# A change to a kernel

A Trainium2 kernel in raw Bass. Each change is traced through the code before it is run; then its result is given, and at the end why.

## The inputs

From the reference program:

~~~python
D_MODEL = 1024
BATCH = 1
SEQ = 512
DEPTH = 1
GRID_W = 64
N_MEM = 256
HEAD_DIM = 64
NA_HEADS = 6
NA_WIDTH = NA_HEADS * HEAD_DIM
NA_WIN_ROWS = 8
NA_WIN_COLS = 16
RW_HEADS = 6
RW_WIDTH = RW_HEADS * HEAD_DIM
DECAY_LORA = 64
AAA_LORA = 64
GATE_LORA = 128
MEM_HEADS = 4
MEM_WIDTH = MEM_HEADS * HEAD_DIM
N_BRANCH = 3
N_EXPERTS = 16
EC_CAPACITY = 2
EXPERT_FF = 2 * D_MODEL
RMS_EPS = 1e-6
GN_EPS = 64e-5
IN_WIDTHS = (NA_WIDTH, NA_WIDTH, NA_WIDTH, RW_WIDTH, RW_WIDTH, RW_WIDTH, DECAY_LORA, AAA_LORA, GATE_LORA, MEM_WIDTH, D_MODEL, D_MODEL, D_MODEL)
D_IN = sum(IN_WIDTHS)
CHUNK = 64
MIX_A_WIDTH = D_MODEL // 2
MIX_B_WIDTH = D_MODEL - MIX_A_WIDTH
A_GROUPS = 8
A_GROUP_DIM = MIX_A_WIDTH // A_GROUPS
A_BLOCK = 128
B_HEADS = 8
B_HEAD_DIM = MIX_B_WIDTH // B_HEADS
B_LEFT_CHUNKS = 8
B_BAND = (B_LEFT_CHUNKS + 1) * CHUNK
REL_CLIP = 128
PEER_HEADS = 8
PEER_NKEYS = 128
PEER_EXPERTS = PEER_NKEYS * PEER_NKEYS
PEER_QDIM = 256
PEER_HALF = PEER_QDIM // 2
EPS = 1e-6
def setup_inputs(seed=0):
    out = dict(first_inputs(seed))
    for name, value in second_inputs(seed + 1).items():
        if name != "x":
            out[name + "_2"] = value
    return out
def setup_inputs(seed=0):
    import zlib
    import numpy as np
    out = dict(_drawn_inputs(seed))
    spreads = {}
    factors = {'norm_mix_g': 3.11,
     'norm_mem_g': 8.0,
     'na_rpb': 5.493,
     'rw_mu_w': 7.635,
     'rw_w2': 2.843,
     'rw_a0': 3.193,
     'rw_k_k': 27.675,
     'rw_k_a': 4.714,
     'rw_ln_g': 23.326,
     'rw_ln_b': 18.137,
     'norm_ffn_g': 3.375,
     'ln_mix_g_2': 3.97,
     'gmlp_norm_g_2': 20.282,
     'q_norm_g_2': 8.0,
     'k_norm_g_2': 8.0,
     'rel_bias_2': 24.149,
     'ln_ffn_g_2': 64.0,
     'gmlp_b_s_2': 3.545}
    for name, (base, spread) in spreads.items():
        noise = np.random.default_rng([zlib.crc32(name.encode()), seed]).standard_normal(out[name].shape)
        drawn = base * np.exp(spread * noise) if base else spread * noise
        out[name] = jnp.asarray(drawn.astype(out[name].dtype))
    for name, factor in factors.items():
        out[name] = (out[name] * factor).astype(out[name].dtype)
    return out
~~~

## The kernel

This version passes the check below. Parts that the changes do not touch are left out, as marked.

~~~python
import itertools
import math
import numpy as np
import concourse.bass as bass
from concourse import mybir
F32, F32R, I32, U32 = mybir.dt.float32, mybir.dt.float32r, mybir.dt.int32, mybir.dt.uint32
ACT, ALU, AX = mybir.ActivationFunctionType, mybir.AluOpType, mybir.AxisListType
ADD, SUB, MUL, MAX = ALU.add, ALU.subtract, ALU.mult, ALU.max
C_IDENT, C_ONES, C_M4, C_LVL, C_EYE, C_HEADS, C_SPREAD, C_SCAN, C_BD, C_IOTA, C_WM, C_EM, C_ES, C_END = (
    0, 128, 256, 512, 896, 960, 992, 1280, 1792, 1920, 2432, 2560, 2688, 2696)
(K_MIX, K_MEM, K_FFN, K_MIX2, K_FFN2, K_MU, K_MUWA, K_W0, K_A0, K_KK, K_KA, K_RK, K_LNG, K_LNB, K_QN, K_KN, K_END) = (
    0, 8, 16, 24, 32, 40, 58, 60, 66, 72, 75, 78, 81, 84, 87, 88, 89)
BASE = 16512
O_COLS, O_SMALL, O_RING, O_X, D0, O_TAIL = 2696, 2792, 2984, 9128, 13224, 36824
WORDS = 53208
NS = 3
# ... lines 17 to 26 left out
class Engine:
# ... lines 28 to 32 left out
    def wait_ge(self, *names):
        for name in names:
            if name in self.c.point:
                self.at_least(*self.c.point[name])
            else:
                assert not self.c.strict, name
# ... lines 39 to 52 left out
    def dma(self, out, in_, sem, name):
        s = self.sems[sem]
        self.c.total[sem] = self.c.total.get(sem, 0) + 16
        self.e.dma_start(out, in_).then_inc(s, 16)
        self.c.set(name, s, self.c.total[sem])
# ... lines 58 to 128 left out
        before = [(self.name, n - k)] if n >= k else list(self.first)
# ... lines 130 to 134 left out
def block_program(nc, I, O):
    def T(name, off, *shape, dt=F32):
        n = int(np.prod(shape))
        assert off + n <= WORDS, (name, off, shape)
        a = nc.alloc_sbuf_tensor_at(name, [128, n], dt, offset=BASE + 4 * off, align_bytes=4)[:, :]
        if len(shape) == 1:
            return a
        names = "abcd"[:len(shape)]
        return a.rearrange("p (" + " ".join(names) + ") -> p " + " ".join(names), **dict(zip(names, shape)))
    def A(name, off, *shape, dt=F32):
        assert D0 + off + int(np.prod(shape)) <= O_TAIL, (name, off, shape)
        return T(name, D0 + off, *shape, dt=dt)
    def L(name, off, *shape, dt=F32):
        return T(name, O_TAIL + off, *shape, dt=dt)
# ... lines 149 to 151 left out
    cons = T("cons", 0, C_END)
    ident, ones = cons[:, 0:128], cons[:, C_ONES:C_ONES + 128]
    cols = T("cols", O_COLS, K_END)
    small = T("small", O_SMALL, 192)
    ring = [T(f"ring{i}", O_RING + 2048 * i, 2048) for i in range(NS)]
    X = T("x", O_X, 4, 1024)
# ... lines 158 to 163 left out
    def sp_tile(sp, t, after):
        sp.wait_ge(*after)
        sp.dma(ring[t % NS], I["wt"][t], f"ring{t % NS}", ("tile", t))
# ... lines 167 to 176 left out
    AR = T("rw_ar", EXO, 3, 4, 256)
    P1, P2 = T("rw_p1", EXO, 3, 512), T("rw_p2", EXO + 1536, 3, 512)
    SB = [T(f"spill{i}", EXO + 3072 + 512 * i, 512) for i in range(2)]
    W2 = T("w2a2", O_X, 2, 384)
    M4s = [A("m4_0", T1o, 6, 256), T("m4_1", O_X, 6, 256)]
# ... lines 182 to 185 left out
    AToks = [A("tok_0", o_, 4, 384), T("tok_1", O_X + 1536, 4, 384)]
    SS = [A(f"state{i}", o_ + 1536 + 384 * i, 3, 64) for i in range(2)]
    Ro = 8724
    Ats, U0s = [A("at_0", Ro, 3, 128), T("at_1", O_X + 3072, 3, 128)], [A("u0_0", Ro + 768, 384), T("u0_1", O_X + 3456, 384)]
    MV, U = A("mv_a", Ro + 384, 384), A("u_a", Ro + 1152, 384)
    dst11 = [p[:, c, 1:513] for p in (pr, pk, pv) for c in range(3)] + [pw[:, 1:513], lg]
    def dv_chunk(dv, n):
        hi, lo = HB[n % 2]
        w = w8(ring[n // 2 % NS])[:, :, 128 * (n % 2):128 * (n % 2) + 128]
# ... lines 195 to 248 left out
    def sp_start(sp):
        sp.dma(cons, I["consts"], "consts", "consts")
        sp.dma(cols, I["cols"], "cols", "cols")
        sp.dma(X, I["x"].rearrange("(a p) f -> p a f", p=128), "x", "x")
        for t in range(6):
            sp_tile(sp, t, [("wlo", 2 * (t - NS) + 1)] if t >= NS else [])
# ... lines 255 to 375 left out
    def sp_filler(sp):
        for m in range(35):
            for k in range(8):
                n = 12 + m
                if k == 3 and n % 2 == 0:
                    sp_tile(sp, n // 2, [("wlo", n - 2 * NS + 1)])
# ... lines 382 to 389 left out
            sp.dma(p_dram[:, 512 * m:512 * m + 512], SB[q], f"spill{q}", ("spilled", m))
# ... lines 391 to 405 left out
        before = iter(())
# ... lines 407 to 642 left out
        b, use, before = turn.next()
# ... lines 644 to 661 left out
        b, use, before = turn.next()
# ... lines 663 to 857 left out
    def sp_rw(sp):
        fill = Filler(sp_filler(sp))
        def prep(d):
# ... lines 861 to 864 left out
            sp.dma(W2, I["w2a2"].rearrange("p (a b) -> p a b", a=2), "w2a2", ("w2a2", d))
            yield from PREP
            if d:
                sp.wait_ge(("prep", 1), ("k_new", 1))
                sp.dma(mx, I["mem"].rearrange("(a p) f -> p a f", p=128), "mem", "mem")
                sp.wait_ge(("spilled", 9), ("spilled", 10))
                sp.dma(mq, p_dram[:, 4608:5632].rearrange("p (a b) -> p a b", a=2), "mq", "mq")
# ... lines 872 to 915 left out
    def kv_operands(half, a, k):
        w = w8(ring[(MEM_T + half) % NS])
        q = slice(128 * a, 128 * a + 128)
        return (w[:, k, q], mT[:, k, :]) if half == 0 else (mT[:, k, q], w[:, k, :])
    qTn, kTn, vtn = A("na_q", 0, 3, 512), A("na_k", 1536, 3, 512), T("na_v", O_X, 4, 384)
# ... lines 921 to 924 left out
    N3, G2 = L("n_3", 0, 3, 512), T("g2", O_X + 1536, 384)
    N5, N4 = T("n_5", O_X + 1920, 512), T("n_4", O_X + 2432, 512)
# ... lines 927 to 964 left out
        ps, use, before = out_bank(("var",))
# ... lines 966 to 1138 left out
    def sp_mid(sp):
        sp.wait_ge(("y_ps", 1, 7), ("y", 1, 7))
        sp.dma(G2, I["g2"], "g2", "g2")
        sp.wait_ge(("kv_ps", 1, 1))
        sp.dma(qTn, p_dram[:, 0:1536].rearrange("p (a b) -> p a b", a=3), "na_q", "na_q")
        sp.dma(kTn, p_dram[:, 1536:3072].rearrange("p (a b) -> p a b", a=3), "na_k", "na_k")
        for c in range(3):
            sp.dma(vtn[:, :, 128 * c:128 * c + 128], p_dram[:, 3072 + 512 * c:3584 + 512 * c].rearrange("p (a b) -> p a b", a=4),
                   "na_v", "na_v")
        sp.dma(nb, I["nab"].rearrange("p (a b) -> p a b", a=6), "na_bias", "na_bias")
    def b_tile(m):
        return KV_T + m
    def ac_btile(ac, m, tile, taken, n0=0):
# ... lines 1152 to 1154 left out
        ac.act(hi, w8(ring[tile % NS]), ACT.Copy, name=(taken, "hi", m))
    def dv_btile(dv, m, tile, taken):
        hi, lo = HB2[m % 2]
        dv.wait_ge((taken, "hi", m))
        dv.tt(lo, w8(ring[tile % NS]), hi.bitcast(F32), SUB, name=(taken, "lo", m))
# ... lines 1160 to 1164 left out
    def sp_merge(sp):
# ... lines 1166 to 1169 left out
        for f2 in range(4):
# ... lines 1171 to 1174 left out
            sp.dma(sgs[f2], p_dram[:, 512 * (11 + 6 * f2):512 * (17 + 6 * f2)].rearrange("p (a b) -> p a b", a=6),
                   f"gates{f2}", ("gates", f2))
        sp.wait_ge(("mid_o_ps", "na", 2))
        sp.dma(X, I["x"].rearrange("(a p) f -> p a f", p=128), "x", "x_again")
# ... lines 1179 to 1181 left out
        sp.dma(rt, I["rt"].rearrange("p (a b) -> p a b", a=8), "router", "router")
# ... lines 1183 to 1303 left out
    slots = GA + ring + GR
# ... lines 1305 to 1310 left out
    def expert_tiles():
        for c in range(8):
            for fh in range(2):
                for nm in ("eg", "eu"):
                    for k2 in range(4):
                        for e2 in range(2):
                            yield I[nm][2 * c + e2, fh, k2]
            for f2 in range(8):
                for e2 in range(2):
                    yield I["ed"][2 * c + e2, f2]
    def sp_moe(sp):
        for n, src in enumerate(expert_tiles()):
# ... lines 1323 to 1325 left out
            elif s < 8:
                sp.wait_ge(("wo_ps", 3, 3), ("br", "lo", 7))
            elif s < 11:
# ... lines 1329 to 1331 left out
            sp.dma(slots[s], src, f"slot{s}", ("etile", n))
    def po_moe(po):
        po.signals("pool_moe")
        po.wait_ge(*[("xn1", i) for i in range(4)])
        po.dma(h_dram.rearrange("(a p) f -> p a f", p=128), XN1, "h_stored", "h_stored")
# ... lines 1337 to 1431 left out
        xt = Turn("moe_x", XBK)
        def turn_x(c):
            for k4 in range(2):
                b, use, _ = xt.next()
                dv.wait_ge(("xe_ps", c, k4))
                if c >= 2:
                    dv.wait_ge((UBK[0], c - 2, 1))
                for q in range(4):
                    k = 4 * k4 + q
                    dv.ts(XT[c % 2][:, k, :], PS[b][:, 128 * q:128 * q + 128], col(K_FFN + k), MUL, name=use if q == 3 else None)
            dv.mark(("xt", c))
        turn_x(0)
        for c in range(8):
            if c >= 2:
                dv.wait_ge(("put_ps", c - 2, 3, 1))
            dv.ts(PM[c % 2], cons[:, C_IOTA:C_IOTA + 512], ti8[:, c:c + 1], ALU.is_equal, tv8[:, c:c + 1], MUL, name=("place", c))
            for fh in range(2):
                for n in range(2):
                    a = AC[:, 1024 * fh + 512 * n:1024 * fh + 512 * n + 512]
                    dv.wait_ge((UBK[0], c, fh), ("silu", c, fh))
                    dv.tt(a, a, PS[UBK[n]], MUL, name=("gated", c, fh))
                xt.next(), xt.next()
            if c + 1 < 8:
                turn_x(c + 1)
            for i in range(4):
                for n in range(2):
                    b, use, _ = xt.next()
                    dv.wait_ge(("put_ps", c, i, n))
                    dv.tt(X[:, i, 512 * n:512 * n + 512], X[:, i, 512 * n:512 * n + 512], PS[b], ADD, name=use)
                if c == 7:
                    dv.mark(("x_block", i))
        dv.mark("x_moe")
    def ac_moe(ac):
        ac.signals("act_moe")
        ac.wait_ge("logits")
        ac.act(lgt, lgt, ACT.Exp, name="exp_r")
        xt = Turn("moe_x", XBK)
        xt.next(), xt.next()
        for c in range(8):
            for fh in range(2):
                for n in range(2):
                    ac.wait_ge((GBK[0], c, fh))
                    if c:
                        ac.wait_ge(("at_ps", c - 1, fh, 1))
                    ac.act(AC[:, 1024 * fh + 512 * n:1024 * fh + 512 * n + 512], PS[GBK[n]], ACT.Silu, name=("silu", c, fh))
                for f4 in range(2):
                    b, use, _ = xt.next()
                    f0 = 8 * fh + 4 * f4
                    ac.wait_ge(("at_ps", c, fh, f4))
                    if c:
                        ac.wait_ge(("down_ps", c - 1))
                    ac.act(AT[:, f0:f0 + 4, :], PS[b].rearrange("p (a b) -> p a b", a=4), ACT.Copy, name=use)
                    ac.mark(("act_t", c, fh, f4))
            if c + 1 < 8:
                xt.next(), xt.next()
            for n in range(2):
                ac.wait_ge(("down_ps", c))
                if c >= 2:
                    ac.wait_ge(("put_ps", c - 2, 3, 1))
                ac.act(YE[c % 2][:, 512 * n:512 * n + 512], PS[DBK[n]], ACT.Copy, name=("ye", c))
            xt.next(skip=7)
    def M(name, off, *shape, dt=F32):
        assert off + int(np.prod(shape)) <= WORDS - D0, (name, off, shape)
        return T(name, D0 + off, *shape, dt=dt)
    XN = [M(f"xn{i}", o, 1024) for i, o in enumerate((0, 1024, 14336, 15360))]
    TN = [M(f"xn_mix{i}", 16384 + 1024 * i, 1024) for i in range(2)]
    gate_sq, gate_sp = M("gate_sq", 14336, 512), [M(f"gate_sp{i}", 14848 + 512 * i, 512) for i in range(2)]
    QT = [M("query0", 4096, 16, 256), M("query1", 23600, 16, 256)]
    sk = M("sub_keys", 8192, 16, 128)
    k2_, v2 = M("k_2", 10240, 4, 512), M("v_2", 12288, 4, 512)
    gT, aT = M("g_t", 14336, 8, 256), M("a_t", 16384, 8, 256)
    uv, fT = M("gate_uv", 18432, 2, 2, 512), M("f_t", 18432, 8, 256)
    ws = M("w_s", 20480, 8, 128)
    cand, rowb = M("cand", 21504, 256), M("row_gain", 21760, 1024)
    qk = M("qk_rows", 23600, 2, 2, 512)
    PT2 = [M(f"prob_t2_{i}", 23600 + 1024 * i, 4, 256) for i in range(2)]
    Pb2 = [M(f"prob_2_{i}", 25648 + 512 * i, 512) for i in range(3)]
    JK = M("jk", 25648, 1024)
    ab = [M(f"bias_2_{i}", 27184 + 512 * i, 512) for i in range(2)]
    q2, grow = T("q_2", 256, 4, 256), T("gate_gain", 1280, 512)
# ... lines 1512 to 1526 stand in the diff
        elif p:
            sp.wait_ge(("am", 0, 12 + 2 * h + 1))
        else:
            sp.wait_ge(("moe", 383))
        sp.dma(ab[h % 2], I["abias"][:, 512 * h:512 * h + 512], f"bias{h % 2}", ("bias", p, h))
    def sp_pass(sp, p):
        for m in range(3):
            sp_tile2(sp, p, m)
        if p == 0:
            sp.dma(rowb, I["rows"][:, 0:1024], "row_gain", ("final_g", 0))
            sp.dma(grow, I["rows"][:, 2048:2560], "gate_gain", "gate_gain")
            sp.dma(bs_, I["bsT"], "b_s", "b_s")
            sp.wait_ge("x_moe")
            sp.dma(ws, I["wsT"].rearrange("p (a b) -> p a b", a=8), "w_s", "w_s")
        for m in range(3, 6):
            sp_tile2(sp, p, m)
        sp.wait_ge(("n3", "x", 2 * p + 1))
        sp.dma(rowb, I["rows"][:, 1024:2048], "row_gain", ("ffn_g", p))
        sp_bias(sp, p, 0)
        sp_bias(sp, p, 1)
        for m in range(6, 9):
            sp_tile2(sp, p, m)
        for h in range(2, 8):
            sp_bias(sp, p, h)
            if h < 6:
                sp_tile2(sp, p, 7 + h)
        sp_tile2(sp, p, 13)
        if p == 0:
            sp.dma(sk, I["skT"].rearrange("p (a b) -> p a b", a=16), "sub_keys", "sub_keys")
        for m in range(14, 22):
            sp_tile2(sp, p, m)
            if p == 0 and m == 14:
                sp.wait_ge(("xn3g", 1))
                sp.dma(rowb, I["rows"][:, 0:1024], "row_gain", ("final_g", 1))
    UNITS = [(h, j) for h in range(8) for j in range(2)]
    def pe_pass(pe, p, turn, wide):
        def rows_of(m, j, b):
            w = w8(ring2(TILES * p + m))
            for k in range(8):
                pe.mm(PS[b][:, 256 * j:256 * j + 256], gT[:, k, 128 * j:128 * j + 128], w[:, k, :], k == 0, k == 7,
                      ("used", TILES * p + m) if j and k == 7 else None)
        def project(m):
            b, use, before = wide.next()
            pe.wait_ge(("tile2", TILES * p + m), ("g", p, 5), ("g", p, 7), *before)
            rows_of(m, 0, b)
            yield
            rows_of(m, 1, b)
            yield
        for _ in range(3):
            yield
        for c2 in range(4):
            b, use, before = turn.next()
            pe.wait_ge(("n3", 2 * p + 1), *before)
            for x in range(4):
                pe.tr(PS[b][:, 128 * x:128 * x + 128], TN[x % 2][:, 128 * (2 * c2 + x // 2):128 * (2 * c2 + x // 2) + 128], ident,
                      ("g_ps", p, c2) if x == 3 else None)
            if c2 % 2:
                yield
        for m in range(5):
            yield from project(m)
        def turn_rows(x):
            for j in range(2):
                b, use, before = turn.next()
                pe.wait_ge(("qk_n", p, x), *before)
                for c in range(4):
                    pe.tr(PS[b][:, 128 * c:128 * c + 128], qk[:, j, x, 128 * c:128 * c + 128], ident, ("qk_ps", p, x, j) if c == 3 else None)
            yield
        yield from turn_rows(0)
        yield from project(5)
        yield from turn_rows(1)
        filler = itertools.chain.from_iterable(project(m) for m in range(6, 10))
        for u in range(19):
            if u < 16:
                h, j = UNITS[u]
                r = slice(64 * (h % 2), 64 * (h % 2) + 64)
                b, use, before = turn.next()
                n = 128 * (2 * p + j + 1)
                pe.wait_ge(("q2", p, 1), ("k2", p, 1), *before)
                pe.mm(PS[b][:, 0:n], q2[r, h // 2, 128 * j:128 * j + 128], k2_[r, h // 2, 0:n], name=("s_ps2", p, u))
            next(filler, None)
            if u in (12, 13):
                j = u - 12
                b, use, before = turn.next()
                pe.wait_ge(("gv_n", p, j), "w_s_m", *before)
                for q in range(8):
                    pe.mm(PS[b][:, 64 * q:64 * q + 64], ws[:, q, :], uv[:, j, 0, 64 * q:64 * q + 64], name=("sp_ps", p, j) if q == 7 else None)
            if u in (15, 16):
                j = u - 15
                b, use, before = turn.next()
                pe.wait_ge(("gu", p, j), *before)
                for c in range(4):
                    pe.tr(PS[b][:, 128 * c:128 * c + 128], uv[:, j, 1, 128 * c:128 * c + 128], ident, ("gu_ps", p, j) if c == 3 else None)
            if 2 <= u < 18:
                w = u - 2
                n = 2 * p + UNITS[w][1] + 1
                b, use, before = turn.next()
                pe.wait_ge(("prob", p, w), *before)
                for k in range(n):
                    pe.tr(PS[b][:, 128 * k:128 * k + 128], Pb2[w % 3][:, 128 * k:128 * k + 128], ident, ("t_ps2", p, w) if k == n - 1 else None)
            if u >= 4 and u % 2 == 0:
                h = u // 2 - 2
                n = 2 * p + 2
                b, use, before = turn.next()
                orow = slice(64 * (h % 2), 64 * (h % 2) + 64)
                pe.wait_ge(("pt", p, 2 * h + 1), ("v2", p, 1), *before)
                for k in range(n):
                    lo = 128 * max(0, k - 2 * p)
                    pe.mm(PS[b][orow, lo:256], v2[:, k, 64 * h:64 * h + 64], PT2[h % 2][:, k, lo:256], k == 0, k == n - 1,
                          ("o_ps2", p, h) if k == n - 1 else None)
            yield
        for m in range(O0, P0):
            b, use, before = turn.next()
            w = w8(ring2(TILES * p + m))
            for j in range(2):
                pe.wait_ge(("tile2", TILES * p + m), ("aT", p, 7), ("aG", p, 1), *before)
                for k in range(8):
                    pe.mm(PS[b][:, 256 * j:256 * j + 256], aT[:, k, 128 * j:128 * j + 128], w[:, k, :], k == 0, k == 7,
                          ("used", TILES * p + m) if j and k == 7 else None)
# ... lines 1645 to 1655 left out
    def ac_pass(ac, p, turn, wide):
# ... lines 1657 to 1671 left out
        def out(m, dst, f, done, between=()):
# ... lines 1673 to 1676 left out
            ac.wait_ge(("used", TILES * p + m))
            if p and m == GV0:
                ac.wait_ge(("used", P0 + 7))
# ... lines 1680 to 1721 left out
        for u in range(19):
# ... lines 1723 to 1745 left out
            if 2 <= u < 18:
# ... lines 1747 to 1753 left out
                elif j == 0:
# ... lines 1755 to 1771 left out
    def dv_pass(dv, p, turn, wide):
# ... lines 1773 to 1805 left out
        def head_norm(x):
# ... lines 1807 to 1809 left out
            if p:
                dv.wait_ge(("used", P0 - 1))
# ... lines 1812 to 1837 left out
        yield
        turn.next(), turn.next()
        yield
        sc = st8[:, 8:10]
        for u in range(19):
            if u < 16:
                h, j = UNITS[u]
                i = 2 * p + j
                b, use, _ = turn.next()
                n = 128 * (i + 1)
                dv.wait_ge(("s_ps2", p, u), ("bias", p, h))
                if u >= 3:
                    dv.wait_ge(("t_ps2", p, u - 3))
                dv.ttr(Pb2[u % 3][:, 0:n], PS[b][:, 0:n], ab[h % 2][:, 384 - 128 * i:512], -1.0, 3.0e38, ADD, ALU.min, sm2(u)[0], name=use)
                dv.mark(("am", p, u))
            if u == 10:
                dv.wait_ge(("gv_sq", p, 1))
                dv.ts(sc, sc, 1.0 / 512, MUL, 1e-6, ADD, name=("gv_var", p))
            if u == 11:
                dv.wait_ge(("gv_std", p))
                dv.recip(sc, sc)
                for j in range(2):
                    dv.wait_ge("gate_gain")
                    dv.stt(uv[:, j, 0, :], uv[:, j, 0, :], sc[:, j:j + 1], grow, MUL, MUL, name=("gv_n", p, j))
            if u in (12, 13):
                j = u - 12
                b, use, _ = turn.next()
                tmp = gate_sp[j]
                dv.wait_ge(("sp_ps", p, j), "b_s", ("gate", p, 3))
                dv.tt(tmp.rearrange("p (a b) -> p a b", a=8), PS[b].rearrange("p (a b) -> p a b", a=8),
                      bc(bs_.rearrange("p (a b) -> p a b", b=1), 64), ADD, name=use)
                dv.tt(uv[:, j, 1, :], uv[:, j, 1, :], tmp, MUL, name=("gu", p, j))
            if u in (15, 16):
                turn.next()
            if 1 <= u <= 16:
                w = u - 1
                l = sm2(w)[1]
                P = Pb2[w % 3][:, 0:128 * (2 * p + UNITS[w][1] + 1)]
                dv.wait_ge(("ae", p, w))
                dv.recip(l, l)
                dv.ts(P, P, l, MUL, name=("prob", p, w))
            if 2 <= u < 18:
                turn.next()
            if u >= 4 and u % 2 == 0:
                h = u // 2 - 2
                orow = slice(64 * (h % 2), 64 * (h % 2) + 64)
                b, use, _ = turn.next()
                dv.wait_ge(("o_ps2", p, h))
                dv.cp(aT[orow, 4 + h // 2, :], PS[b][orow, 0:256], name=use)
                dv.mark(("aT", p, h))
            yield
        for m in range(O0, P0):
            n = m - O0
            b, use, _ = turn.next()
            yield
            dv.wait_ge(("used", TILES * p + m))
            x = X[:, a:b_ + 1, 256 * n:256 * n + 256]
            dv.tt(x, x, pair(PS[b]), ADD, name=use)
            if n == 3:
                dv.mark(("x_2", p))
            yield
        for i in (a, b_):
            q = root("x3", i, i)
            dv.ts(XN[i], X[:, i, :], q, MUL, name=("xn3", i))
            yield
        yield from features("f", "f_ps", fT, K_FFN2)
        dv.wait_ge(("ffn_g", p))
        for i in (a, b_):
            dv.tt(XN[i], XN[i], rowb, MUL, name=("xn3g", i))
    def po_mix2(po):
        po.wait_ge("w_s")
        po.tt(ws, ws, row3(cons[:, C_WM:C_WM + 128], 8), MUL, name="w_s_m")
    st_, siu, sif = M("top_s", 22784, 2, 16), M("top_i", 22816, 2, 16, dt=U32), M("top_if", 22848, 2, 16)
    posu, pai = M("pos", 22880, 16, dt=U32), M("pos_2", 22896, 2, 16, dt=U32)
    pf, e12, oh = M("pos_f", 22928, 2, 16), M("pick_i", 22960, 2, 16), M("onehot", 22992, 2, 16, 16)
    eidx = [M(f"eidx{i}", 28208 + 128 * i, 128, dt=I32) for i in range(2)]
    soft, dots = M("soft", 28464, 2, 128), M("dots", 28720, 2, 128)
    sc4, best = M("score", 28976, 2, 2, 128), M("best", 29488, 8, 16)
    diag = [T(f"diag{i}", o, 128) for i, o in enumerate((1792, 1936, 2064, 2192))]
    low, tot, inv = (small[:, 64 + 32 * n:96 + 32 * n] for n in range(3))
# ... lines 1918 to 1927 stand in the diff
        held, slots = [None] * len(ROW_BUFFERS), []
        for n in range(512):
            s = min((held[s] is not None, held[s] if held[s] is not None else s, s) for s, (_, first, _) in enumerate(ROW_BUFFERS) if n >= first)[2]
            slots.append((s, ROW_BUFFERS[s][2] if held[s] is None else ("sum", held[s])))
            held[s] = n
        return slots
    ROW_SLOTS = row_slots()
    def row_group(n):
        return (n,) if n < GROW else (n, n + 1)
    def peer_order():
        for m in range(2):
            yield ("p", 0, m)
            yield ("q", 0, m)
        yield ("s", 0, 0)
        yield ("t", 0, 0)
        done, p, owed = 0, 2, []
        pass_rows = [4 + 18 * k // 5 for k in range(51)]
        n = 0
        while n < 512:
            group = row_group(n)
            need = min(32 * STEPS, STEPS * (32 + group[-1]) // 16)
            while done < need:
                if done % 13 == 0 and p < 8:
                    yield ("p", 0, p)
                    owed.append(("q", 0, p))
                    p += 1
                if done % 13 == 6 and owed:
                    yield owed.pop(0)
                g, step = done // STEPS, done % STEPS
                if step == 20 and g < 31:
                    yield ("s", (g + 1) // 8, (g + 1) % 8)
                if step == 24 and g < 31:
                    yield ("t", (g + 1) // 8, (g + 1) % 8)
                yield ("c", g // 8, g % 8, step)
                done += 1
            for m in group:
                yield ("u", m)
# ... lines 1965 to 1970 stand in the diff
                yield ("m",)
            if 0 <= n - 190 < 48 and (n - 190) % 6 == 0:
                yield ("p", 1, (n - 190) // 6)
            if 0 <= n - 194 < 48 and (n - 194) % 6 == 0:
                yield ("q", 1, (n - 194) // 6)
            n = group[-1] + 1
    def sp_peer(sp):
        for i in range(4):
            sp.wait_ge(("rows_end", i))
            sp.dma(O.rearrange("(a p) f -> p a f", p=128)[:, i, :], X[:, i, :], "out", ("stored", i))
    def after_pass(turn, wide):
        left = [("b2a", turn.n - 1 - x) for x in range(6)] + [("b2r", wide.n - 1 - x) for x in range(2)]
        return Turn("b2b", [0, 1, 2], left), Turn("b2w", [3], left), Turn("peer", [4, 5], left), left
    def pe_peer(pe):
        pe.signals("pe_mix2")
        free = ["x_moe", ("act_t", 7, 1, 1), ("ye", 7)]
        turn, wide = Turn("b2a", list(range(6)), free), Turn("b2r", [6, 7], free)
        for _ in pe_pass(pe, 0, turn, wide):
            pass
        pe.signals("pe_peer")
        turn, wide, few, left = after_pass(turn, wide)
        second = pe_pass(pe, 1, turn, wide)
        for ev in peer_order():
            if ev[0] == "m":
                next(second, None)
            elif ev[0] == "p":
                p, m = ev[1:]
                s = TILES * p + P0 + m
                b, use, before = few.next()
                w = w8(ring2(s))
                pe.wait_ge(("tile2", s), ("f", p, 5), ("f", p, 7), *before)
                for a in range(2):
                    for k in range(8):
                        pe.mm(PS[b][:, 256 * a:256 * a + 256], w[:, k, 128 * a:128 * a + 128], fT[:, k, :], k == 0, k == 7,
                              ("used", s) if a and k == 7 else None)
            elif ev[0] == "s":
                i, h = ev[1:3]
                b, use, before = few.next()
                pe.wait_ge(("query", i // 2, h), "sub_keys", *before)
                for q in range(2):
                    pe.mm(PS[b][:, 128 * q:128 * q + 128], QT[i // 2][:, 2 * h + q, 128 * (i % 2):128 * (i % 2) + 128], sk[:, 2 * h + q, :],
                          name=("score_ps", i, h) if q else None)
            elif ev[0] == "w":
                for n in ev[1]:
                    i, k = n // 128, n % 128
                    rows_ = buf_of(n)
                    pe.wait_ge(("diag", n))
                    if k == 0:
                        pe.wait_ge(*left if i == 0 else [("rows_end", i - 1)])
                    for half in range(2):
                        for r in range(2):
                            to = r if half == 0 else 1 - r
                            pe.mm(PS[VB[half]][64 * to:64 * to + 64, :], diag[n % 4][64 * r:64 * r + 64, 64 * r:64 * r + 64],
                                  rows_[64 * r:64 * r + 64, 1024 + 512 * half:1536 + 512 * half], k == 0, k == 127,
                                  ("sum", n) if half and r else None)
            elif ev[0] == "out":
                i = ev[1]
                pe.wait_ge(("crossed", i))
                for r in range(2):
                    to = 1 - r
                    pe.mm(PS[VB[1]][64 * to:64 * to + 64, :], ident[64 * r:64 * r + 64, 64 * r:64 * r + 64],
                          XN[i][64 * r:64 * r + 64, 512:1024], name=("total", i) if r else None)
    def buf_of(n):
        return ROW_BUFFERS[ROW_SLOTS[n][0]][0]
    def ac_peer(ac):
        ac.signals("act_mix2")
        turn, wide = Turn("b2a", list(range(6))), Turn("b2r", [6, 7])
        for _ in ac_pass(ac, 0, turn, wide):
            pass
        ac.signals("act_peer")
        turn, wide, few, _ = after_pass(turn, wide)
        second, banks = ac_pass(ac, 1, turn, wide), {}
        for ev in peer_order():
            if ev[0] == "n":
                next(second, None)
            elif ev[0] in ("p", "s"):
                banks[ev] = few.next()
            elif ev[0] == "q":
                p, m = ev[1:]
                b, use, _ = banks[("p", p, m)]
                ac.wait_ge(("used", TILES * p + P0 + m))
                ac.act(QT[p][:, 2 * m:2 * m + 2, :], pair(PS[b]), ACT.Copy, name=use)
                ac.mark(("query", p, m))
            elif ev[0] == "t":
                i, h = ev[1:]
# ... lines 2056 to 2061 left out
            elif ev[0] == "c":
                i, h, s = ev[1:]
# ... lines 2064 to 2068 left out
            elif ev[0] == "u":
                n = ev[1]
                group = row_group(n if n < GROW else n - n % 2)
                if n == group[-1]:
                    i, k = group[0] // 128, group[0] % 128
                    d = dots[:, i % 2, k:k + len(group)]
                    ac.wait_ge(("dot", n))
                    ac.act(d, d, ACT.Gelu_apprx_tanh, name=("gelu", n))
            elif ev[0] == "w":
                for n in ev[1]:
# ... lines 2079 to 2085 left out
            elif ev[0] == "out":
                i = ev[1]
                ac.wait_ge(("sum", 128 * i + 127), ("dot", 128 * i + 127))
                ac.act(XN[i][:, 512:1024], PS[VB[1]], ACT.Copy, name=("crossed", i))
    def dv_choose(dv, i, h):
        S_ = sc4[:, h % 2, :, :]
        g = 8 * i + h
        dv.wait_ge(("score", i, h))
        for q in range(2):
            dv.max8(st_[:, q, 0:8], S_[:, q, :])
            yield
            dv.index8(siu[:, q, 0:8], st_[:, q, 0:8], S_[:, q, :])
            yield
            dv.strike8(S_[:, q, :], st_[:, q, 0:8], S_[:, q, :], -3.0e38)
            yield
            dv.max8(st_[:, q, 8:16], S_[:, q, :])
            yield
            dv.index8(siu[:, q, 8:16], st_[:, q, 8:16], S_[:, q, :], name=("sc_free", i, h))
            yield
        dv.cp(sif, siu)
        yield
        dv.tt(cand.rearrange("p (a b) -> p a b", a=16), bc(st_[:, 0, :].rearrange("p (a b) -> p a b", b=1), 16),
              st_[:, 1, :].rearrange("p (a b) -> p a b", a=1).to_broadcast([128, 16, 16]), ADD)
        yield
        if i:
            dv.wait_ge(("soft", i - 1, h))
        dv.max8(best[:, h, 0:8], cand)
        yield
        dv.index8(posu[:, 0:8], best[:, h, 0:8], cand)
        yield
        dv.strike8(cand, best[:, h, 0:8], cand, -3.0e38)
        yield
        dv.max8(best[:, h, 8:16], cand)
        yield
        dv.index8(posu[:, 8:16], best[:, h, 8:16], cand)
        yield
        dv.ts(low[:, g:g + 1], best[:, h, 0:1], -1.0, MUL, name=("low", i, h))
        yield
        dv.ts(pai[:, 0, :], posu, 4, ALU.logical_shift_right)
        yield
        dv.ts(pai[:, 1, :], posu, 15, ALU.bitwise_and)
        yield
        dv.cp(pf, pai)
        yield
        dv.tt(oh, pf.rearrange("p a (b c) -> p a b c", c=1).to_broadcast([128, 2, 16, 16]),
              io16.rearrange("p (c a) b -> p c a b", c=1).to_broadcast([128, 2, 16, 16]), ALU.is_equal)
        yield
        dv.tt(oh, oh, sif.rearrange("p a (c b) -> p a c b", c=1).to_broadcast([128, 2, 16, 16]), MUL)
        yield
        dv.reduce(e12, oh, ADD)
        yield
        dv.stt(eidx[i % 2][:, 16 * h:16 * h + 16], e12[:, 0, :], 128.0, e12[:, 1, :], MUL, ADD, name=("eidx", i, h))
        yield
        dv.wait_ge(("soft", i, h))
        dv.recip(inv[:, g:g + 1], tot[:, g:g + 1])
        yield
        e = soft[:, i % 2, 16 * h:16 * h + 16]
        dv.ts(e, e, inv[:, g:g + 1], MUL, name=("inv", i, h))
        yield
    def dv_peer(dv):
        dv.signals("dve_mix2")
        turn, wide = Turn("b2a", list(range(6))), Turn("b2r", [6, 7])
        for _ in dv_pass(dv, 0, turn, wide):
            pass
        dv.signals("dve_peer")
        turn, wide, few, _ = after_pass(turn, wide)
        second = dv_pass(dv, 1, turn, wide)
        head, step = None, dv.n
        for ev in peer_order():
            if ev[0] == "n":
                next(second, None)
            elif ev[0] == "c":
                i, h, s = ev[1:]
                if s == 0:
                    head = dv_choose(dv, i, h)
                dv.link = step
                next(head)
                step = dv.n
                dv.link = None
            elif ev[0] == "u":
                n = ev[1]
                i, k = n // 128, n % 128
# ... lines 2168 to 2174 stand in the diff
                    x = X[:, i, 512 * half:512 * half + 512]
                    dv.tt(x, x, PS[VB[half]], ADD, name=("rows_end", i), free=True)
    def po_peer(po):
        po.signals("pool_mix2")
        po_mix2(po)
        for n in range(512):
            i, k = n // 128, n % 128
            s, freed = ROW_SLOTS[n]
            po.wait_ge(("eidx", i, k // 16))
            if freed is not None:
                po.wait_ge(freed)
            po.gather(buf_of(n), I["peer_uv"], eidx[i % 2][:, k:k + 1], f"gb{s}", ("row", n))
    def pe_program(pe):
        pe_start(pe)
        pe_rw(pe)
        pe_mid(pe)
        pe_merge(pe)
        pe_moe(pe)
        pe_peer(pe)
    def dv_program(dv):
        dv_start(dv)
        dv_rw(dv)
        dv_mid(dv)
        dv_merge(dv)
        dv_moe(dv)
        dv_peer(dv)
    def ac_program(ac):
        ac_start(ac)
        ac_rw(ac)
        ac_mid(ac)
        ac_merge(ac)
        ac_moe(ac)
        ac_peer(ac)
    def po_program(po):
        po_start(po)
        po_rw(po)
        po_moe(po)
        po_peer(po)
    def sp_program(sp):
        sp_start(sp)
        sp_rw(sp)
        sp_mid(sp)
        sp_merge(sp)
        sp_moe(sp)
        sp_pass(sp, 0)
        sp_pass(sp, 1)
        sp_peer(sp)
        for name, n in sorted(sp.c.total.items()):
            sp.at_least(sp.sems[name], n)
    class Semaphores(dict):
        def __missing__(self, name):
            self[name] = nc.alloc_semaphore(name)
            return self[name]
    counts, sems = Counts(), Semaphores()
    for program, kind in ((pe_program, Tensor), (dv_program, Lanes), (ac_program, Scalar), (po_program, Lanes), (sp_program, Engine)):
        program(kind(Still(), counts, sems))
    counts.strict, counts.total = True, {}
    with nc.Block() as block:
        @block.tensor
        def _(e):
            pe_program(Tensor(e, counts, sems))
        @block.vector
        def _(e):
            dv_program(Lanes(e, counts, sems))
        @block.scalar
        def _(e):
            ac_program(Scalar(e, counts, sems))
        @block.gpsimd
        def _(e):
            po_program(Lanes(e, counts, sems))
        @block.sync
        def _(e):
            sp_program(Engine(e, counts, sems))
def constants():
    c = np.zeros((128, C_END), np.float32)
    p = np.arange(128)
    c[:, 0:128] = np.eye(128)
    same = (p[:, None] // 64) == (p[None, :] // 64)
    c[:, C_ONES:C_ONES + 128] = same
    t = np.arange(64)
# ... lines 2255 to 2278 left out
def layouts(a):
# ... lines 2280 to 2289 left out
    wt2 = [tiles(np.concatenate([w2[:, 1024:2560], w2[:, 512:1024], w2[:, 0:512]], 1)), tiles(f["w_out_2"][0]), tiles(f["peer_w_query_2"][0])]
    wt = np.concatenate(parts, 0)
    def col(v, n):
        return v.reshape(n, 128).T
    cols = [col(f["norm_mix_g"][0], 8), col(f["norm_mem_g"][0], 8), col(f["norm_ffn_g"][0], 8), col(f["ln_mix_g_2"][0], 8),
            col(f["ln_ffn_g_2"][0], 8), col(f["rw_mu_rkv"][0].reshape(-1), 18),
            np.concatenate([f["rw_mu_w"][0].T, f["rw_mu_a"][0].T], 0),
# ... lines 2297 to 2317 left out
    return {
        "x": f["x"][0], "mem": f["mem"][0], "wt": wt, "wt2": np.concatenate(wt2, 0), "cols": cols, "consts": constants(),
# ... lines 2320 to 2326 left out
        "wsT": f["gmlp_w_s_2"][0].transpose(2, 0, 1).reshape(128, 1024), "bsT": f["gmlp_b_s_2"][0].T,
# ... lines 2328 to 2330 left out
def kernel(**inputs):
# ... lines 2332 to 2335 left out
    I = {k: nc.dram_tensor("in_" + k, v.shape, mybir.dt.from_np(v.dtype), kind="ExternalInput").ap() for k, v in arrays.items()}
    O = nc.dram_tensor("out_0", (512, 1024), mybir.dt.float32, kind="ExternalOutput").ap()
    block_program(nc, I, O)
    r = run_bass_kernel_spmd(nc, [{"in_" + k: v for k, v in arrays.items()}], core_ids=[0])
    return r.results[0]["out_0"].reshape(1, 512, 1024)
~~~

## The check

Each version is built for the chip and then run in the instruction-level simulator with its race detector on. The run must end, and the outputs must be finite and agree with the reference within bounds. A version can fail by a data race, a semaphore race, a deadlock, NaN or inf, wrong values, a read of memory that it has not written, or a refusal by the build. The simulator fills memory that was never written with NaN and refuses most reads of bytes that still belong to an earlier tile. The race detector takes semaphore waits and drains, with what follows from them, as order. Queue order serves between TensorE's matmuls and transposes, except in the row-tile case below; on another engine it does not order a compute instruction's write after an earlier compute instruction's read, whatever the distance. It also counts as data races, when nothing orders them, two engines on one PSUM bank and 32-partition quadrant, reads included; two matmuls from different row tiles of one tiling mode into one bank and quadrant; and two Pool instructions in which different Q7 cores both read or both write the same 16 partitions, the cores being counted from each operand's start partition. A wait on an engine's compute instruction covers its earlier compute instructions. Most reads of SBUF or PSUM bytes last written under another tensor's name are refused, padding included.

## Change 1, to the kernel above

~~~diff
--- before.py
+++ after.py
@@ -1512,15 +1512,17 @@
     bs_, hs, st8 = small[:, 160:168], small[:, 168:184], small[:, 8:32]
     TILES = 22
     Q0, K0, V0, GV0, GU0, O0, P0 = 0, 2, 4, 6, 8, 10, 14
+    def slot2(s):
+        return (s + 1) % NS if s < TILES else (s - TILES) % 2
     def ring2(s):
-        return ring[(s + 1) % NS]
+        return ring[slot2(s)]
     def sp_tile2(sp, p, m):
         s = TILES * p + m
         if s < NS:
             sp.wait_ge(("moe", (369, 370, 383)[s]))
         else:
-            sp.wait_ge(("used", s - NS))
-        sp.dma(ring2(s), I["wt2"][m], f"ring{(s + 1) % NS}", ("tile2", s))
+            sp.wait_ge(("used", s - (NS if s < TILES else 2)))
+        sp.dma(ring2(s), I["wt2"][m], f"ring{slot2(s)}", ("tile2", s))
     def sp_bias(sp, p, h):
         if h >= 2:
             sp.wait_ge(("am", p, 2 * h - 3))
@@ -1548,9 +1550,10 @@
             sp_tile2(sp, p, m)
         for h in range(2, 8):
             sp_bias(sp, p, h)
-            if h < 6:
+            if h < 6 - p:
                 sp_tile2(sp, p, 7 + h)
-        sp_tile2(sp, p, 13)
+        for m in range(13 - p, 14):
+            sp_tile2(sp, p, m)
         if p == 0:
             sp.dma(sk, I["skT"].rearrange("p (a b) -> p a b", a=16), "sub_keys", "sub_keys")
         for m in range(14, 22):
@@ -1918,10 +1921,11 @@
     io16 = cons[:, C_IOTA:C_IOTA + 16].rearrange("p (a b) -> p a b", a=1)
     EARLY = [M(f"gb{i}", 29744 + 2048 * i, 2048) for i in range(5)] + [M("gb5", 2048, 2048)]
     MIDDLE = [M(f"gb{6 + i}", o, 2048) for i, o in enumerate((10240, 12288, 16384))]
-    LATE = [T(f"gb{9 + i}", O_RING + 2048 * i, 2048) for i in range(3)] + [M("gb12", 18432, 2048)]
-    STEPS, GROW = 27, 236
+    THIRD = T("gb9", O_RING + 2 * 2048, 2048)
+    LATE = [T(f"gb{10 + i}", O_RING + 2048 * i, 2048) for i in range(2)] + [M("gb12", 18432, 2048)]
+    STEPS, GROW, ADD_LAG = 27, 236, 2
     VB = [6, 7]
-    ROW_BUFFERS = [(t, 0, None) for t in EARLY]
+    ROW_BUFFERS = [(t, 0, None) for t in EARLY] + [(THIRD, 0, ("used", 19))]
     ROW_BUFFERS += [(t, 172, ("used", TILES + P0 - 1)) for t in MIDDLE]
     ROW_BUFFERS += [(t, GROW, ("used", 2 * TILES - 1)) for t in LATE]
     def row_slots():
@@ -1965,6 +1969,10 @@
             yield ("w", group)
             if group[-1] % 128 == 127:
                 yield ("out", group[-1] // 128)
+            if n > 127 and n % 128 == ADD_LAG:
+                yield ("add", n // 128 - 1)
+            if group[-1] == 511:
+                yield ("add", 3)
             if n - 3 in pass_rows:
                 yield ("n",)
             if n in pass_rows:
@@ -2168,7 +2176,7 @@
                 u = buf_of(n)[:, 0:1024]
                 dv.wait_ge(("row", n), ("xn3g", i))
                 dv.ttr(u, u, XN[i], 1.0, 0.0, MUL, ADD, dots[:, i % 2, k:k + 1], name=("dot", n), free=True)
-            elif ev[0] == "out":
+            elif ev[0] == "add":
                 i = ev[1]
                 dv.wait_ge(("total", i))
                 for half in range(2):
~~~

### Trace

1. Hunks in order.
 - `slot2`, `ring2`, `sp_tile2`: pass-1 tiles (s = 22..43) go to ring slots 0 and 1 only, with reuse distance 2. DMA semaphores `ring0` and `ring1` follow.
 - `sp_pass`: for p = 1 the tile inside the bias loop stops at h = 4, and tiles 12 and 13 follow the loop.
 - Buffers: ring slot 2 becomes `THIRD` ("gb9"), usable from gather 0 after `("used", 19)`. LATE becomes ring slots 0 and 1 plus gb12. `ADD_LAG = 2` is new.
 - `peer_order`: a new event `("add", i)`.
 - `dv_peer`: the reading of PSUM banks 6 and 7 into `X` moves from "out" to "add".

2. Pass-0 slots, `(s + 1) % NS`: s = 0→1, 1→2, 2→0, ..., 19→2, 20→0, 21→1. Slot 2 holds s = 1, 4, ..., 19, so 19 is its last pass-0 tile. Pass 1: s = 22→0, 23→1, 24→0, ..., 43→1.
 The waits are `("used", s - 2)`. s = 22 waits for 20, the last user of slot 0; s = 23 waits for 21, the last of slot 1; s = 24 waits for 22. Each matches its slot's last reader, and that reader had waited for the earlier load, so increments on `ring0` and `ring1` do not overlap.

3. Does the tighter ring hang SP against PE in pass 1? By hand, SP issues s = 22..27 waiting for 20..25, all projections that PE runs before the unit loop. Then come biases 0 and 1, and s = 28, 29, 30 waiting for used 26, 27, 28.
 - m = 6 is consumed by PE at u = 0, 1, so used 28 comes at u = 1, which needs only bias 0 and tile 28.
 - h = 2: bias 2 waits for `("am", 1, 1)`; s = 31 waits for used 29 (m = 7, u = 3). At u = 2 and 3 DVE needs bias 1, already issued.
 - h = 3: bias 3 waits for am 3; s = 32 waits for used 30 (m = 8, u = 5). `s_ps2` 5 reuses the bank of unit 4, which needs bias 2, already issued.
 - h = 4: bias 4 waits for am 5; s = 33 waits for used 31 (m = 9, u = 7). Unit 6 needs bias 3, already issued.
 - h = 5, 6, 7: biases only, waiting for am 7, 9, 11. Each was made with biases issued earlier.

4. What would tile m = 12 have done at h = 5? s = 34 waits for used 32, which PE produces only after u = 18, and that needs biases 6 and 7. `if h < 6 - p` keeps it out, and `range(13 - p, 14)` issues 12 and 13 afterwards. For p = 0 this is h < 6 and tile 13, as before. No tile is lost: 9, 10, 11, then 12, 13.
 The tail: s = 34 waits for 32, 35 for 33, 36 for 34, up to 43 for 41. All are PE events in that order.

5. `THIRD`: offset O_RING + 4096 = 7080, length 2048, ending at 9128 = O_X. That is exactly ring slot 2. The bytes are written by `po.gather` under "gb9" before DVE and PE read them through `buf_of`, so the name is consistent. Names gb0..gb12 stay unique and the count is 6 + 1 + 3 + 3 = 13.

6. Can gather 6 hang on used 19? `row_slots` gives n = 0..5 to EARLY and n = 6 to index 6. Tile 19 is event ("p", 0, 5), emitted at done = 39. For n = 0, need = 27·32//16 = 54, so it precedes ("u", 0) and every "w". SP loads s = 19 after used 16. No gather stands behind it, so the wait is met.
 Gather 7 takes slot 0 with ("sum", 0). n = 172 takes the first MIDDLE; n = 236 takes LATE after used 43. The last pass-1 "p" event is at n = 190 + 42 = 232, ahead of w(236). In-order PE completion makes used 43 cover used 42 for slot 0.

7. When does "add" fire? Single rows below 236: n = 130 gives add(0). Groups of two use even n: 258 gives add(1), 386 gives add(2). The group starting at 510 gives add(3). Each fires exactly once. PE and Scalar skip the event in their elif chains, and DVE no longer acts on "out".

8. Suspicion: PE's w(128) waits for `("rows_end", 0)`, while DVE first runs everything up to u(130). Is anything in that window produced by PE after w(128)?
 - Rows: gather 130 needs sum 123 with seven buffers. Already issued.
 - "c" steps: need is 270 at n = 128, 271 at 129, 273 at 130. The steps are g = 10, steps 0..2. Its ("s", 1, 2) was emitted at done = 263 and "t" at 267, both before u(128). Step 20 does not fall inside the window.
 - "n" events: pass_rows has 126 (k = 34) and 130 (k = 35), so DVE resumes the pass at n = 129, k = 34. PE's k = 34 step ran at n = 126. PE makes 3 + 2 + 10 + 1 + 2 + 1 = 19 steps before the unit loop, so k = 34 is u = 15. DVE's u = 15 needs `s_ps2` 15 and `t_ps2` 12, both PE steps up to that one. The first part of DVE's pass is left out, so its step count is not visible there.
 - Scalar: diag for 128..130 reuses slots of 124..126; its printed "u" waits for dots DVE has already made.

9. Same question at 258. Need goes 487 to 491: g = 18, steps 1..4, with no "s". At 386: 703 to 707, g = 26, steps 1..4. The passes are over. With thirteen buffers, gathers 258 and 259 need sums around 246. No cycle appears.

10. Data order under the lag. PSUM banks 6 and 7: PE "out" follows `crossed`, DVE add waits for `("total", i)`, and the next k = 0 matmul waits for rows_end(i). That keeps the PSUM bank rule of the Trainium skill, that two engines must not meet in one bank and quadrant. Pass 1 uses banks 0..3 and the choosers 4 and 5.
 Does dots race now that u(256) comes before add(1)? `dots[:, 0]` from block 0 was last read before crossed(0), and add(0) at n = 130 waited for total(0). For block 3 on `dots[:, 1]`, add(1) at 258 serves the same way.

11. `X[:, i]` with `free=True`: its earlier DVE writes precede dot(128i + 127), which feeds diag, sum and total, so the wait covers them. `XN[i]` is overwritten by Scalar only after `("dot", 128 * i + 127)`, while u(128..130) read `XN[1]`. SP stores after rows_end(i).

12. Weighing: no race, cycle, lost tile or aliasing was found. The riskiest new access is the gather into ring slot 2 from row 6, closed by `(THIRD, 0, ("used", 19))` with pass 1 confined to slots 0 and 1. The riskiest order is the lagged add against PE's rows_end wait, closed by the step counts in 8. The residue is the unseen start of DVE's pass. A pass is expected.

Verdict before the run: it passes the check (chance of passing: 87 in 100).

### Result

The version passed the check. It also gave the right result on a Trainium2 chip.

## Why change 1 passed

A near version deadlocked:

~~~text
DeadlockException: Deadlock detected!
simulate(): machine quiescent with 40 timeline(s) still parked — deadlock:
  Core 0: DVE waits for SP, SP waits for PE, PE waits for DVE.
  Core 0: DVE is stuck at I-15353 (EventSemaphore, just before kernel.py:105): bias0 (Sem183) is 112 and must be >= 128. SP I-26577 (DMACopy, kernel.py:56) would add 16, but comes 1 instruction after I-26575, where SP is stuck.
  Core 0: SP is stuck at
~~~

From that version to this one:

~~~diff
--- before.py
+++ after.py
@@ -1551,7 +1551,8 @@
         for h in range(2, 8):
             sp_bias(sp, p, h)
-            if h < 6:
+            if h < 6 - p:
                 sp_tile2(sp, p, 7 + h)
-        sp_tile2(sp, p, 13)
+        for m in range(13 - p, 14):
+            sp_tile2(sp, p, m)
         if p == 0:
             sp.dma(sk, I["skT"].rearrange("p (a b) -> p a b", a=16), "sub_keys", "sub_keys")
~~~

The easiest break was SP's single queue in pass 1, now that a tile waits for `("used", s - 2)`. Tile m = 12 is s = 34 and waits for used 32. That is m = 10, which PE multiplies only after the 19 unit steps, behind `("aT", p, 7)`. DVE reaches that mark only with biases 6 and 7, which the same SP queue has still to issue. `if h < 6 - p` stops the interleaved tiles at h = 4, and `range(13 - p, 14)` puts 12 and 13 behind all the biases. The earlier tiles wait only for m = 9 or below, consumed by u = 7.

The near version keeps `if h < 6`, so tile 12 goes out at h = 5, before bias 6. Its message fits: `bias0` gets 64 from pass 0 and 48 from biases 0, 2 and 4 of pass 1, which is 112; bias 6 would make 128. SP's stuck line is cut off, so its wait for used 32 is likely, not named. In the passing kernel above, reuse distance 3 made s = 34 wait for used 31, reached at u = 7.

The rule is from the code and message: a queue must not hold a DMA behind a wait that needs that DMA.

The trace in hindsight. Step 4 decided it: it asked what tile 12 would do at h = 5 and named the wait that stops the near version.

Step 3 has one false phrase, "all projections that PE runs before the unit loop": used 20 and 21 are pass-0 query tiles, events ("p", 0, 6) and ("p", 0, 7), emitted at done = 52 and 65, so rows 0 and 8. Both come early enough, and only 22 to 25 are projections.

Steps 8, 10 and 11 lean partly on left-out lines: the start of DVE's pass and Scalar's "w" branch with diag. The recounted step numbers (19 PE steps, u = 15 at k = 34, needs 270 to 273) hold. The pass settles the lagged add in the simulator; the chip run gave the right result.

To carry over. When a shared ring loses a slot, recompute for each load which consumer its wait now names, and check that this consumer needs no DMA placed later on the same issuing queue.
